# A change to a kernel

A Trainium2 kernel in Tile for eight cores. Each change is traced through the code before it is run; then its result is given, and at the end why.

## The inputs

From the reference program:

~~~python
D_MODEL = 2048
BATCH = 1
SEQ = 256
DEPTH = 1
GRID_W = 64
CTX_LEN = 256
HEAD_DIM = 128
N_HEADS = D_MODEL // HEAD_DIM
HEADS_A = N_HEADS // 2
HEADS_B = N_HEADS - HEADS_A
KV_A = 2
KV_B = 2
WINDOW = 128
BLOCK = 128
FFN_HIDDEN = -(-8 * D_MODEL // 768) * 256
ROPE_THETA = 10000.0
EPS = 1e-6
ATTN_SCALE = HEAD_DIM ** -0.5
DN_ALPHA = (2.0 * DEPTH) ** 0.25
DN_BETA = (8.0 * DEPTH) ** -0.25
QA_W = HEADS_A * HEAD_DIM
KA_W = KV_A * HEAD_DIM
QB_W = HEADS_B * HEAD_DIM
KB_W = KV_B * HEAD_DIM
IN_WIDTH = QA_W + 2 * KA_W + QB_W + 2 * KB_W
IN_SPLITS = [QA_W, QA_W + KA_W, QA_W + 2 * KA_W, QA_W + 2 * KA_W + QB_W, QA_W + 2 * KA_W + QB_W + KB_W]
MIX_WIDTH = QA_W + QB_W
kernel_name = 'hybrid_window_sink_global_qknorm_dit_layer'
_drawn_inputs = setup_float32
def setup_float32(seed: int = 0) -> dict:
    key = jax.random.key(0)
    ks = jax.random.split(key, 20)
    f32 = jnp.float32
    nrm = lambda k, shape, s: jax.random.normal(k, shape, f32) * s
    D, F, L = D_MODEL, FFN_HIDDEN, DEPTH
    return {
        'x': nrm(ks[0], (BATCH, SEQ, D), 1.0),
        'c': nrm(ks[1], (BATCH, D), 1.0),
        'ctx': nrm(ks[2], (BATCH, CTX_LEN, D), 1.0),
        'c_ctx': nrm(ks[3], (D,), 1.0),
        'w_ada': nrm(ks[4], (L, D, 6 * D), 0.3 * D ** -0.5),
        'b_ada': nrm(ks[5], (L, 6 * D), 0.02),
        'w_in': nrm(ks[6], (L, D, IN_WIDTH), D ** -0.5),
        'q_norm_g': 1.0 + nrm(ks[7], (L, HEAD_DIM), 0.02),
        'k_norm_g': 1.0 + nrm(ks[8], (L, HEAD_DIM), 0.02),
        'sink_logit': nrm(ks[9], (L, HEADS_A), 0.5),
        'w_out': nrm(ks[10], (L, MIX_WIDTH, D), DN_BETA * MIX_WIDTH ** -0.5),
        'ln1_g': 1.0 + nrm(ks[11], (L, D), 0.02),
        'ln1_b': nrm(ks[12], (L, D), 0.02),
        'w_gate': nrm(ks[13], (L, D, F), D ** -0.5),
        'w_up': nrm(ks[14], (L, D, F), D ** -0.5),
        'w_down': nrm(ks[15], (L, F, D), DN_BETA * F ** -0.5),
        'ln2_g': 1.0 + nrm(ks[16], (L, D), 0.02),
        'ln2_b': nrm(ks[17], (L, D), 0.02),
    }
def setup_float32(seed=0):
    import zlib
    import numpy as np
    out = dict(_drawn_inputs(seed))
    spreads = {}
    factors = {'ctx': 8.0,
     'c_ctx': 6.478,
     'b_ada': 7.828,
     'w_in': 3.805,
     'q_norm_g': 8.0,
     'k_norm_g': 8.0,
     'sink_logit': 8.0,
     'w_out': 3.706,
     'ln1_g': 7.826,
     'ln1_b': 8.156,
     'ln2_g': 8.492,
     'ln2_b': 8.223}
    for name, (base, spread) in spreads.items():
        noise = np.random.default_rng([zlib.crc32(name.encode()), seed]).standard_normal(out[name].shape)
        drawn = base * np.exp(spread * noise) if base else spread * noise
        out[name] = __import__('jax').numpy.asarray(drawn.astype(out[name].dtype))
    for name, factor in factors.items():
        out[name] = (out[name] * factor).astype(out[name].dtype)
    return out
def setup_inputs():
    return {k: jnp.asarray(v).astype(jnp.bfloat16) for k, v in setup_float32(0).items()}
~~~

## The kernel

This version passes the check below.

~~~python
import numpy as np
import ml_dtypes
from concourse import mybir
import concourse.bass as bass
from concourse.libnrt import PhysicalAddress
from concourse.kernels.custom_comms.operand import DstId, remote_transfer
from concourse.kernels.custom_comms.subchip_allgather import NODE, get_dma_mask_from_physical, plan
G8 = [list(range(8))]
BF = mybir.dt.bfloat16
F16 = mybir.dt.float16
F32 = mybir.dt.float32
ALU = mybir.AluOpType
ACT = mybir.ActivationFunctionType
AX = mybir.AxisListType
EPS = 1e-6
ALPHA = 2.0 ** 0.25
SCALE = 128 ** -0.5
ALL = ("core_a", "core_b", "hbm")
NEG = -1e30
AFTER = mybir.DependencyInfo(mybir.DependencyClass.Sync, mybir.DependencyReason.DATA)
def input_shard_spec():
    return {
        "x": (None, None, ALL),
        "ctx": (None, None, ALL),
        "w_out": (None, None, ALL),
        "w_gate": (None, None, ALL),
        "w_up": (None, None, ALL),
        "w_down": (None, ALL, None),
        "ln1_g": (None, ALL),
        "ln1_b": (None, ALL),
    }
def _consts():
    p = np.arange(128)
    R, q = p // 16, p % 16
    W = np.zeros((128, 136), np.float32)
    W[p, 7 + 8 * q] = 1.0
    E = np.zeros((128, 128), np.float32)
    E[p, q * 8 + R] = 1.0
    blk = (p[:, None] // 8 == p[None, :] // 8).astype(np.float32) / 8
    cl = np.concatenate([W, E, blk], 1).astype(ml_dtypes.bfloat16)
    inv = (10000.0 ** (-np.arange(0, 64, 2, dtype=np.float64) / 64))
    ang = np.arange(64)[None, :] * np.concatenate([inv] * 4)[:, None]
    ch = np.concatenate([np.cos(ang), np.sin(ang)], 1).astype(np.float16)
    cc = np.zeros((8, 128, 22), np.float32)
    for r in range(8):
        isB = float(r >= 4)
        cc[r, :, 0] = -0.5 * isB
        cc[r, :, 1] = isB
        for j in range(2):
            if r < 4:
                cc[r, :, 2 + 8 * j + 2 * r + j] = 1.0
        cc[r, :, 18] = NEG * isB
        cc[r, :, 19] = r % 2
        cc[r, :, 20] = (1 - isB) * (1 - r % 2)
        cc[r, :, 21] = (1 - isB) * (r % 2)
    return cl, ch, cc
def kernel(tc, ins, outs):
    with tc.manual_schedule():
        _body(tc, ins, outs)
def _body(tc, ins, outs):
    nc = tc.nc
    out = outs[0]
    cl_np, ch_np, cc_np = _consts()
    cl_d = nc.inline_tensor(cl_np, name="cl_d")
    ch_d = nc.inline_tensor(ch_np, name="ch_d")
    cc_d = nc.inline_tensor(cc_np, name="cc_d")
    with tc.sbuf_pool(name="sb", bufs=1) as sb, tc.sbuf_pool(name="tmp", bufs=2) as tmp, tc.psum_pool(
        name="ps", bufs=8
    ) as pp:
        def T(shape, dt, name, tag=None):
            return sb.tile(shape, dt, name=name, tag=tag or name)
        def PS(name, dt=F32):
            return pp.tile([128, 512 if dt == F32 else 1024], dt, tag="ps", name=name)
        def after(inst, *others):
            for o in others:
                tc.add_manual_dep(inst.ins, o.ins.name, AFTER, reason="order of the DMA queue")
        mm = nc.tensor.matmul
        ual = T([128, 8, 512], F16, "ual")
        krl = T([128, 8 * 516], F16, "krl")
        ua = yrl = ual
        kr = krl[:, 0:2048].rearrange("p (R f) -> p R f", R=8)
        za = [krl[:, 2064 * t : 2064 * t + 2064].rearrange("p (R f) -> p R f", R=8) for t in range(2)]
        yr = [[yrl[:, 4 * tt + fc] for fc in range(4)] for tt in range(2)]
        vr = T([128, 8, 256], F16, "vr")
        kf = T([128, 256], F16, "kf")
        vs = T([128, 256], F16, "vs")
        oa = [T([128, 8, 256], F16, "oa%d" % j) for j in range(2)]
        g2t = T([128, 8, 256], F16, "g2t")
        sta = T([128, 8, 4], F32, "sta")
        x1r = T([128, 2, 256], F16, "x1r")
        fal = T([128, 2, 8, 256], BF, "fal")
        fa = [fal[:, tt] for tt in range(2)]
        shared = [ual, krl, vr, kf, vs, *oa, g2t, sta, x1r, fal]
        pid = nc.sync.partition_id()
        xs = [T([128, 2, 256], BF, "xs%d" % s) for s in range(2)]
        c2 = T([128, 2, 16], BF, "c2")
        cb = T([128, 256], BF, "cb")
        ch = T([128, ch_np.shape[1]], F16, "ch")
        qkg = T([128, 2], BF, "qkg")
        sk = T([128, 8], BF, "sk")
        for dst, src in (
            (xs[0][:], ins["x"][0].rearrange("(a p) f -> p a f", p=128)),
            (xs[1][:], ins["ctx"][0].rearrange("(a p) f -> p a f", p=128)),
            (c2[:, 0, :], ins["c"][0].rearrange("(p k) -> p k", p=128)),
            (c2[:, 1, :], ins["c_ctx"].rearrange("(p k) -> p k", p=128)),
            (ch[:], ch_d[:, :]),
            (qkg[:, 0:1], ins["q_norm_g"][0].rearrange("(p o) -> p o", o=1)),
            (qkg[:, 1:2], ins["k_norm_g"][0].rearrange("(p o) -> p o", o=1)),
            (sk[:], ins["sink_logit"][:, :].to_broadcast([128, 8])),
        ):
            nc.scalar.dma_start(out=dst, in_=src)
        wa_v = ins["w_ada"][0].rearrange("(p k) n -> p k n", p=128)
        wa = [T([128, 16, 256], BF, "wa%d" % j) for j in range(4)]
        def load_ada(j, dst, h, n=2):
            w = 16 // n
            return nc.sync.dma_start(
                out=dst[:, w * h : w * h + w, :],
                in_=wa_v[:, w * h : w * h + w, bass.ds(pid * 256 + j * 2048, 256)],
            )
        load_ada(0, wa[0], 0)
        load_ada(0, wa[0], 1)
        b6 = T([128, 256], BF, "b6")
        nc.vector.memset(b6[:], 0.0)
        nc.sync.dma_start(out=b6[0:6, :],
                          in_=ins["b_ada"][0].rearrange("(j q) -> j q", j=6)[:, bass.ds(pid * 256, 256)])
        load_ada(1, wa[1], 0)
        load_ada(1, wa[1], 1)
        ccs = T([128, 22], F32, "ccs")
        nc.sync.dma_start(out=ccs[:], in_=cc_d[bass.ds(pid, 1)].rearrange("a p f -> (a p) f"))
        wi = ins["w_in"][0]
        wkv = T([128, 2, 2, 512], BF, "wkv")
        for ab, c0 in ((0, 1024), (1, 2560)):
            nc.sync.dma_start(
                out=wkv[:, :, ab, :],
                in_=wi[bass.ds(pid * 256, 256), c0 : c0 + 512].rearrange("(m t) n -> m t n", t=2),
            )
        wi_v = wi.rearrange("(R m t) n -> m t R n", m=128, t=2)
        wq = T([128, 2, 8, 256], BF, "wq")
        qoff = pid * 256 + (pid // 4) * 512
        nc.sync.dma_start(out=wq[:, 0], in_=wi_v[:, 0, :, bass.ds(qoff, 256)])
        cs = T([128, 2, 16], F16, "cs")
        nc.scalar.activation(cs[:], c2[:], ACT.Silu)
        nc.scalar.preload_act_table_set("natural_log_exp_and_others")
        identb = cb[:, 0:128]
        rotm = cb[:, 128:256]
        nc.gpsimd.memset(identb, 0.0)
        nc.gpsimd.affine_select(out=identb, in_=identb, compare_op=ALU.not_equal, fill=1.0, base=0,
                                pattern=[[-1, 128]], channel_multiplier=1)
        iv, rv = (a.rearrange("p (a h f) -> p a h f", a=2, h=2) for a in (identb, rotm))
        nc.gpsimd.tensor_scalar(rv[:, :, 0], iv[:, :, 1], -1.0, None, op0=ALU.mult)
        nc.gpsimd.tensor_copy(rv[:, :, 1], iv[:, :, 0])
        onesb = T([128, 128], BF, "onesb")[:]
        nc.vector.memset(onesb, 1.0)
        identh = T([128, 128], F16, "identh")[:]
        nc.vector.tensor_copy(identh, identb)
        epst = T([128, 1], F32, "epst")
        nc.vector.memset(epst[:], EPS)
        mhalf = T([128, 2], F32, "mhalf")
        nc.vector.memset(mhalf[:], -0.5)
        AG = dict(repeat="R p f -> S p R f")
        now = {}
        def send(dst, src, **pat):
            sem = now["sems"].pop(0)
            inc = now["cc"].remote_dma_broadcast_einops(dst, src, remote_sem=sem, **pat)
            return now["cc"].last_trigger, sem, inc, dst
        def pair_send(dst, src):
            sem = now["sems"].pop(0)
            same = plan(2, 0) == plan(2, 1)
            for arm in tc.SwitchCoreId([mybir.EngineType.Pool], n=NODE if same else 4 * NODE):
                me = plan(2, arm.node_id_4 & 1)[arm.pa.phys]
                (w,) = [w for w in me.writes if w.dst != me.phys]
                pa = PhysicalAddress.from_phys(w.dst)
                now["cc"].remote_dma_fused([remote_transfer(
                    dst_ids=[DstId(rid=pa.rid, pnc=pa.pnc)],
                    dma_engine_mask=get_dma_mask_from_physical(me.phys, w.dst) & 0xFFFF,
                    remote_sem=sem.sem, src=src, dst=dst)])
            return None, sem, 16, dst
        def arrive(s):
            now["cc"].wait_inc(s[1], s[2], acquire=[s[3]])
        with tc.collective(replica_groups=G8, shared_outs=[s[:] for s in shared], sems=27) as cc:
            now.update(cc=cc, sems=list(cc.sems))
            junk = cb[:, 0:256]
            def warm(n):
                ps = PS("warm")
                for _ in range(n):
                    mm(ps[:, 0:256], identb, junk, start=True, stop=True)
            xpv = []
            for s in range(2):
                xps = PS("xps", BF)
                xpv.append(xps[:, 0:512].rearrange("p (t n) -> p t n", t=2))
                for t in range(2):
                    for tt in range(2):
                        nc.tensor.transpose(
                            xpv[s][:, t, tt * 128 : tt * 128 + 128], xs[s][:, tt, t::2], identb
                        )
                if s == 0:
                    warm(6)
            ax = T([128, 2, 256], F32, "ax")
            nc.scalar.mul(ax[:], xpv[0], ALPHA)
            bps6 = PS("bps6", BF)
            for t in range(2):
                nc.tensor.transpose(bps6[:, 128 * t : 128 * t + 128], b6[:, t::2], identb)
            mps = PS("mps")
            first = True
            for j in range(2):
                for h in range(2):
                    for t in range(2):
                        for k in range(8 * h, 8 * h + 8):
                            c0 = (j * 2 + t) * 2
                            mm(mps[:, c0 : c0 + 2], wa[j][:, k, t::2], cs[:, :, k], start=first,
                               stop=(j == 1 and t == 1 and k == 15))
                            first = False
                    if (j, h) != (0, 0):
                        warm({(0, 1): 2, (1, 0): 5, (1, 1): 4}[j, h])
            badaf = T([128, 6, 2], F32, "badaf")
            nc.vector.tensor_copy(badaf[:].rearrange("p j t -> p t j"),
                                  bps6[:, 0:256].rearrange("p (t j) -> p t j", t=2)[:, :, 0:6])
            nc.vector.tensor_scalar(badaf[:, 1], badaf[:, 1], 1.0, None, op0=ALU.add)
            nc.vector.tensor_scalar(badaf[:, 4], badaf[:, 4], 1.0, None, op0=ALU.add)
            mods = T([128, 2, 2, 2], F32, "mods")
            nc.vector.tensor_tensor(
                mods[:], mps[:, 0:8].rearrange("p (j t c) -> p j t c", j=2, t=2),
                badaf[:, 0:2, :].unsqueeze(3).to_broadcast([128, 2, 2, 2]), op=ALU.add)
            cos2 = T([128, 2, 256], F16, "cos2")
            sin2 = T([128, 2, 256], F16, "sin2")
            for dst, c0 in ((cos2, 0), (sin2, 64)):
                for j in range(2):
                    nc.gpsimd.tensor_copy(dst[0:64, j].rearrange("p (a b) -> p a b", a=4),
                                          ch[0:64, c0 : c0 + 4].unsqueeze(2).to_broadcast([64, 4, 64]))
                    nc.gpsimd.tensor_copy(dst[64:128, j].rearrange("p (a b) -> p a b", a=4),
                                          ch[64:128, c0 : c0 + 64].unsqueeze(1).to_broadcast([64, 4, 64]))
            us = [T([128, 2, 256], F16, "us%d" % s) for s in range(2)]
            for t in range(2):
                made_u = nc.vector.tensor_scalar(us[0][:, t, :], xpv[0][:, t, :], mods[:, 1, t, 0:1], mods[:, 0, t, 0:1],
                                        op0=ALU.mult, op1=ALU.add)
                nc.scalar.activation(us[1][:, t, :], xpv[1][:, t, :], ACT.Identity,
                                     bias=mods[:, 0, t, 1:2], scale=mods[:, 1, t, 1:2])
            s_u = send(ua[:], us[0][:].rearrange("p t n -> p (t n)"), **AG)
            ksd = T([128, 4, 512], F16, "ksd", tag="wa0")
            vsd = T([128, 4, 4, 128], F16, "vsd", tag="wa1")
            for h in range(4):
                kp = PS("kp")
                for s in range(2):
                    for t in range(2):
                        mm(kp[:, 256 * s : 256 * s + 256], wkv[:, t, h // 2, (h % 2) * 128 : (h % 2) * 128 + 128],
                           us[s][:, t, :], start=(t == 0), stop=(t == 1))
                (nc.scalar.copy if h % 2 else nc.vector.tensor_copy)(ksd[:, h, :], kp[:])
            KV = dict(rearrange="R p S f -> S p R f")
            s_k = send(kr, ksd[:].rearrange("p h (d f) -> p (h d) f", d=2), **KV)
            for tk in range(4):
                vp = PS("vp")
                for t in range(2):
                    mm(vp[:], us[tk // 2][:, t, (tk % 2) * 128 : (tk % 2) * 128 + 128], wkv[:, t, :, 256:512],
                       start=(t == 0), stop=(t == 1))
                made_v = (nc.scalar.copy if tk % 2 else nc.vector.tensor_copy)(
                    vsd[:, :, tk, :], vp[:].rearrange("p (h d) -> p h d", h=4))
            s_v = send(vr[:], vsd[:].rearrange("p h (e k) d -> p (h e) (k d)", e=2), **KV)
            for s in (s_u, s_k, s_v):
                arrive(s)
            uav = ua[:].rearrange("p R (t n) -> p R t n", t=2)
            gate_on = [made_u]
            def load(out_, in_):
                d = nc.sync.dma_start(out=out_, in_=in_)
                if gate_on:
                    after(d, gate_on.pop())
            load(wq[:, 1], wi_v[:, 1, :, bass.ds(qoff, 256)])
            gate_on.append(made_v)
            l1 = T([128, 2, 2], BF, "l1")
            load(l1[:, 0, :], ins["ln1_g"][0].rearrange("(m t) -> m t", t=2))
            load(l1[:, 1, :], ins["ln1_b"][0].rearrange("(m t) -> m t", t=2))
            wa += [T([128, 16, 256], BF, "wa4", tag="wq"), T([128, 16, 256], BF, "wa5", tag="wa2")]
            def load_mod(j, dst, ks=((0, 8), (8, 16))):
                for a, b in ks:
                    load(dst[:, a:b, :], wa_v[:, a:b, bass.ds(pid * 256 + j * 2048, 256)])
            load_mod(2, wa[2])
            load_mod(4, wa[3], ((0, 4),))
            wo = T([128, 16, 256], BF, "wo")
            wo_v = ins["w_out"][0].rearrange("(h p) n -> p h n", p=128)
            mk = T([128, 2, 2, 128], BF, "mk")
            nc.gpsimd.memset(mk[:, 0], 0.0)
            for i, sgn in enumerate((1, -1)):
                nc.gpsimd.affine_select(out=mk[:, 0, i], in_=mk[:, 0, i], compare_op=ALU.is_ge, fill=NEG, base=0,
                                        pattern=[[-sgn, 128]], channel_multiplier=sgn)
            for s in (1, 0):
                nc.gpsimd.tensor_scalar(mk[:, s], mk[:, 0], ccs[:, 20 + s : 21 + s], None, op0=ALU.mult)
            geff = T([128, 2], F32, "geff")
            qkf = T([128, 2], F32, "qkf")
            nc.vector.tensor_copy(qkf[:], qkg[:])
            nc.vector.tensor_scalar(geff[:], qkf[:], -1.0, ccs[:, 1:2], op0=ALU.add, op1=ALU.mult)
            nc.vector.tensor_scalar(geff[:], geff[:], 1.0, None, op0=ALU.add)
            sinkt = T([128, 2, 8], F32, "sinkt")
            for j in range(2):
                nc.vector.tensor_tensor(sinkt[:, j, :], sk[:], ccs[:, 2 + 8 * j : 10 + 8 * j], op=ALU.mult)
            sinkv = T([128, 2], F32, "sinkv")
            nc.vector.tensor_reduce(sinkv[:], sinkt[:], axis=AX.X, op=ALU.add)
            nc.vector.tensor_scalar(sinkv[:], sinkv[:], ccs[:, 18:19], None, op0=ALU.add)
            nsink = T([128, 2], F32, "nsink")
            nc.vector.tensor_scalar(nsink[:], sinkv[:], -1.0, None, op0=ALU.mult)
            rotg = T([128, 2, 128], F16, "rotg")
            cosq = T([128, 512], F16, "cosq")
            cosk = T([128, 256], F16, "cosk")
            gk = T([128, 2], F32, "gk")
            nc.vector.tensor_tensor(gk[:, 1:2], geff[:, 1:2], ccs[:, 19:20], op=ALU.mult)
            nc.vector.tensor_tensor(gk[:, 0:1], geff[:, 1:2], gk[:, 1:2], op=ALU.subtract)
            nc.vector.tensor_scalar(rotg[:, 0, :], rotm, geff[:, 0:1], None, op0=ALU.mult)
            nc.vector.tensor_scalar(rotg[:, 1, :], rotm, gk[:, 0:1], None, op0=ALU.mult)
            nc.vector.tensor_scalar(cosq[:], cos2[:].rearrange("p a b -> p (a b)"), geff[:, 0:1], None, op0=ALU.mult)
            nc.vector.tensor_scalar(cosk[:], cos2[:, 0], gk[:, 0:1], gk[:, 1:2], op0=ALU.mult, op1=ALU.add)
            qps = [PS("qps%d" % j) for j in range(2)]
            def q_mm(t, j, rows=range(8)):
                for R in rows:
                    mm(qps[j][:, 0:256], wq[:, t, R, j * 128 : j * 128 + 128], uav[:, R, t, :],
                       start=(t == 0 and R == 0), stop=(t == 1 and R == 7))
            q_mm(0, 0)
            q_mm(0, 1)
            m2 = T([128, 2, 2], F32, "m2")
            def mod_mm(ps, w, a, b):
                for t in range(2):
                    for k in range(a, b):
                        mm(ps[:, t : t + 1], w[:, k, t::2], cs[:, 0, k : k + 1],
                           start=(t == 0 and k == 0), stop=(t == 1 and k == 15))
            def mod_add(ps, i, j):
                nc.vector.tensor_tensor(m2[:, i, :], ps[:, 0:2], badaf[:, j, :], op=ALU.add)
            qf = T([128, 512], F16, "qf")
            sinf = sin2[:].rearrange("p a b -> p (a b)")
            qsq = T([128, 512], BF, "qsq")
            ksq = T([128, 256], BF, "ksq")
            qg = T([128, 512], F16, "qg")
            kg = T([128, 512], F16, "kg")
            kh = T([128, 256], F16, "kh")
            vh = T([128, 256], F16, "vh")
            qt1 = T([128, 512], F16, "qt1")
            qt2 = T([128, 512], F16, "qt2")
            kt1 = T([128, 256], F16, "kt1")
            kt2 = T([128, 256], F16, "kt2")
            rq = T([128, 4], F32, "rq")
            rqs = T([128, 2, 4], F32, "rqs")
            krst = T([128, 512], F32, "krst")
            kps, vps = PS("kps"), PS("vps")
            def fold(dst, src, rows=range(8)):
                for R in rows:
                    mm(dst[:, 0:256], identh, src[:, R, :], start=(R == 0), stop=(R == 7))
            hx = slice(0, 256)
            kgh = kg[:, hx]
            fold(kps, kr)
            nc.scalar.activation(ksq[:], kps[:, 0:256], ACT.Square)
            nc.scalar.copy(kgh, kps[:, 0:256])
            q_mm(1, 0, range(5))
            kk = PS("kk")
            mm(kk[:, 256:512], onesb, ksq[:], start=True, stop=True)
            q_mm(1, 0, range(5, 6))
            mm(kk[:, 0:256], rotg[:, 1], kgh, start=True, stop=True)
            q_mm(1, 0, range(6, 8))
            nc.vector.tensor_tensor(kt1[:], kgh, cosk[:], op=ALU.mult)
            nc.scalar.activation(krst[:, hx], kk[:, 256:512], ACT.Ln, bias=epst[:], scale=1.0 / 128)
            nc.scalar.activation(krst[:, hx], krst[:, hx], ACT.Exp, scale=ccs[:, 0:1])
            nc.vector.tensor_tensor(kt2[:], kk[:, 0:256], sinf[:, hx], op=ALU.mult)
            nc.vector.tensor_tensor(kt1[:], kt1[:], kt2[:], op=ALU.add)
            made_kh = nc.vector.tensor_tensor(kh[:], kt1[:], krst[:, hx], op=ALU.mult)
            s_kf = pair_send(kf[:], kh[:])
            q_mm(1, 1)
            qss = PS("qss")
            for j in range(2):
                hj = slice(256 * j, 256 * j + 256)
                nc.scalar.copy(qg[:, hj], qps[j][:, 0:256])
                nc.scalar.activation(qsq[:, hj], qps[j][:, 0:256], ACT.Square)
                rps = PS("qrps")
                mm(rps[:, 0:256], rotg[:, 0], qg[:, hj], start=True, stop=True)
                for i in range(2 * j, 2 * j + 2):
                    mm(qss[:, i : i + 1], qsq[:, i * 128 : i * 128 + 128], onesb[:, 0:1], start=True, stop=True)
                fold(vps, vr, range(4 * j, 4 * j + 4))
                nc.vector.tensor_tensor(qt1[:, hj], qg[:, hj], cosq[:, hj], op=ALU.mult)
                nc.vector.tensor_tensor(qt2[:, hj], rps[:, 0:256], sinf[:, hj], op=ALU.mult)
                nc.vector.tensor_tensor(qf[:, hj], qt1[:, hj], qt2[:, hj], op=ALU.add)
            nc.scalar.activation(rq[:], qss[:, 0:4], ACT.Ln, bias=epst[:], scale=1.0 / 128)
            made_vh = nc.scalar.copy(vh[:], vps[:, 0:256])
            nc.scalar.activation(rq[:], rq[:], ACT.Exp, scale=ccs[:, 0:1])
            nc.vector.tensor_scalar(rqs[:, 1], rq[:], -SCALE, None, op0=ALU.mult)
            nc.vector.tensor_scalar(rqs[:, 0], rq[:], SCALE, None, op0=ALU.mult)
            s_vs = pair_send(vs[:], vh[:])
            arrive(s_kf)
            arrive(s_vs)
            gate_on.append(made_kh)
            load_mod(4, wa[3], ((4, 8),))
            load_mod(4, wa[3], ((8, 12),))
            gate_on.append(made_vh)
            load_mod(4, wa[3], ((12, 16),))
            for h in range(2):
                load(wo[:, 8 * h : 8 * h + 8], wo_v[:, 8 * h : 8 * h + 8])
            load_mod(3, wa[4], ((0, 8),))
            ls = [T([128, 2], F32, "ls%d" % j) for j in range(2)]
            es = [T([128, 2], F32, "es%d" % j) for j in range(2)]
            nb = [T([128, 2], F32, "nb%d" % j) for j in range(2)]
            P = [T([128, 512], F16, "P%d" % i) for i in range(4)]
            dgl = [T([128, 2, 128], F16, "dgl%d" % j) for j in range(2)]
            os_ = [T([128, 256], F16, "os%d" % j) for j in range(2)]
            rlb = [T([128, 256], F32, "rlb%d" % j, tag="qt2" if j else "krst") for j in range(2)]
            pts = [T([128, 4, 256], F16, "pts%d" % j) for j in range(2)]
            pt = {}
            sps = []
            s_o = []
            for i in range(4):
                sp = PS("sps")
                sps.append(sp)
                w0 = 128 * (1 - i % 2)
                for s, k_ in enumerate((kh, kf)):
                    c0 = 256 * s
                    mm(sp[:, c0 : c0 + 256], qf[:, i * 128 : i * 128 + 128], k_[:], start=True, stop=False)
                    mm(sp[:, c0 + w0 : c0 + w0 + 128], identb, mk[:, s, i % 2, :], start=False, stop=True)
            modp = [PS("mod")]
            mod_mm(modp[0], wa[2], 0, 16)
            warm(2)
            modp.append(PS("mod"))
            mod_mm(modp[1], wa[3], 0, 8)
            scr = [qsq, T([128, 512], BF, "scr", tag="cosq")]
            def pmax(i):
                j, qt = i // 2, i % 2
                nc.vector.tensor_scalar(scr[i % 2][:], sps[i][:], rqs[:, 1, i : i + 1], nsink[:, j : j + 1],
                                        op0=ALU.mult, op1=ALU.min, accum_out=nb[j][:, qt : qt + 1])
            def pexp(i):
                j, qt = i // 2, i % 2
                nc.scalar.activation(P[i][:], sps[i][:], ACT.Exp, bias=nb[j][:, qt : qt + 1],
                                     scale=rqs[:, 0, i : i + 1], accum_out=ls[j][:, qt : qt + 1])
            def flip(i):
                j, qt = i // 2, i % 2
                for kt in range(4):
                    if qt == 0 and kt % 2 == 0:
                        pt[j, kt // 2] = PS("pt%d" % (kt // 2), F16)
                    c0 = (kt % 2) * 256 + qt * 128
                    nc.tensor.transpose(pt[j, kt // 2][:, c0 : c0 + 128], P[i][:, kt * 128 : kt * 128 + 128], identh)
            def dsum(j):
                nc.vector.tensor_tensor(ls[j][:], ls[j][:], es[j][:], op=ALU.add)
                nc.vector.reciprocal(ls[j][:], ls[j][:])
            def ddiag(j):
                for qt in range(2):
                    nc.vector.tensor_scalar(dgl[j][:, qt], identh, ls[j][:, qt : qt + 1], None, op0=ALU.mult)
            def spread(j):
                rp = PS("rp")
                mm(rp[:, 0:256], onesb, dgl[j][:].rearrange("p a b -> p (a b)"), start=True, stop=True)
                nc.scalar.copy(rlb[j][:], rp[:, 0:256])
            def sink(j):
                nc.scalar.activation(es[j][:], nb[j][:], ACT.Exp, bias=sinkv[:, j : j + 1])
            def pv(j):
                ops = PS("ops")
                for kt in range(4):
                    mm(ops[:, 0:256], (vh, vs)[kt // 2][:, (kt % 2) * 128 : (kt % 2) * 128 + 128], pts[j][:, kt, :], start=(kt == 0), stop=(kt == 3))
                return ops
            def o_send(j, ops):
                made = nc.vector.tensor_tensor(os_[j][:], ops[:, 0:256], rlb[j][:], op=ALU.mult)
                s_o.append(send(oa[j][:], os_[j][:], **AG))
                return made
            def p_copy(j, h, copy):
                copy(pts[j][:, 2 * h : 2 * h + 2].rearrange("p a b -> p (a b)"), pt[j, h][:, 0:512])
            for i in range(2):
                pmax(i)
                pexp(i)
            sink(0)
            pmax(2)
            pexp(2)
            flip(0)
            flip(1)
            warm(3)
            pmax(3)
            p_copy(0, 0, nc.scalar.copy)
            p_copy(0, 1, nc.vector.tensor_copy)
            pexp(3)
            sink(1)
            flip(2)
            warm(2)
            dsum(0)
            ddiag(0)
            mod_add(modp[0], 0, 2)
            ops0 = pv(0)
            spread(0)
            mod_mm(modp[1], wa[3], 8, 16)
            flip(3)
            warm(6)
            dsum(1)
            gate_on.append(o_send(0, ops0))
            load_mod(3, wa[4], ((8, 9),))
            p_copy(1, 0, nc.scalar.copy)
            ddiag(1)
            p_copy(1, 1, nc.vector.tensor_copy)
            spread(1)
            ops1 = pv(1)
            made_o = o_send(1, ops1)
            mod_add(modp[1], 1, 4)
            nc.scalar.preload_act_table_set("silu_and_others")
            for s in s_o:
                arrive(s)
            wgA = [T([128, 2, 8, 256], BF, "wgA%d" % s, tag="wa%d" % s) for s in range(2)]
            wgB = [T([128, 2, 8, 448], BF, "wgB%d" % s) for s in range(2)]
            def load_gu(dst, c0, w, t, which=(0, 1), rows=slice(0, 8)):
                for s in which:
                    nm = ("w_gate", "w_up")[s]
                    load(dst[s][:, t, rows],
                         ins[nm][0].rearrange("(R m t) n -> m t R n", m=128, t=2)[:, t, rows, c0 : c0 + w])
            gate_on.append(made_o)
            load_mod(3, wa[4], ((9, 12), (12, 16)))
            load_gu(wgA, 0, 256, 0, (0,))
            load_gu(wgA, 0, 256, 0, (1,), slice(0, 2))
            wd = T([128, 6, 2048], BF, "wd")
            nc.gpsimd.memset(wd[64:128, 5, :], 0.0)
            shp = PS("mod")
            mod_mm(shp, wa[4], 0, 8)
            warm(5)
            l1f = T([128, 2, 2], F32, "l1f")
            nc.vector.tensor_copy(l1f[:], l1[:])
            av = T([128, 2], F32, "av")
            ga = T([128, 2], F32, "ga")
            bv = T([128, 2], F32, "bv")
            zs = T([128, 2, 258], F16, "zs")
            axa = T([128, 2, 256], F32, "axa", tag="krst")
            nc.vector.tensor_tensor(av[:], l1f[:, 0], m2[:, 1], op=ALU.mult)
            nc.vector.tensor_tensor(ga[:], av[:], m2[:, 0], op=ALU.mult)
            nc.vector.tensor_tensor(bv[:], l1f[:, 1], m2[:, 1], op=ALU.mult)
            nc.vector.tensor_tensor(bv[:], bv[:], badaf[:, 3, :], op=ALU.add)
            nc.vector.tensor_scalar(zs[:, :, 256:257], av[:].unsqueeze(2), -1.0, None, op0=ALU.mult)
            for t in range(2):
                nc.scalar.mul(axa[:, t], ax[:, t], av[:, t : t + 1])
            yps = [PS("yps%d" % t) for t in range(2)]
            def w_out_mm(j, t):
                for R in range(8):
                    mm(yps[t][:, 0:256], wo[:, 2 * R + j, t::2], oa[j][:, R, :],
                       start=(j == 0 and R == 0), stop=(j == 1 and R == 7))
            w_out_mm(0, 0)
            w_out_mm(0, 1)
            w_out_mm(1, 0)
            mod_mm(shp, wa[4], 8, 12)
            mod_mm(shp, wa[4], 12, 16)
            w_out_mm(1, 1)
            z = T([128, 2, 256], F16, "z", tag="pts0")
            z2 = T([128, 2, 256], BF, "z2", tag="pts1")
            def z_eval(dst, t, g, a):
                return nc.vector.scalar_tensor_tensor(
                    dst, yps[t][:, 0:256], g[:, t : t + 1], a[:, t], op0=ALU.mult, op1=ALU.add)
            g1v = m2[:, 0]
            z_eval(zs[:, 0, 0:256], 0, ga, axa)
            made_c = nc.vector.tensor_tensor(zs[:, :, 257:258], shp[:, 0:2].unsqueeze(2), bv[:].unsqueeze(2), op=ALU.add)
            s_z = [send(za[0], zs[:, 0], **AG)]
            z_eval(z[:, 0], 0, g1v, ax)
            nc.scalar.activation(z2[:, 0], z[:, 0], ACT.Square)
            made_z1 = z_eval(zs[:, 1, 0:256], 1, ga, axa)
            s_z.append(send(za[1], zs[:, 1], **AG))
            z_eval(z[:, 1], 1, g1v, ax)
            nc.scalar.activation(z2[:, 1], z[:, 1], ACT.Square)
            warm(5)
            stp = PS("stp")
            for i, src in enumerate((z, z2)):
                for tt in range(2):
                    for t in range(2):
                        c0 = i * 2 + tt
                        mm(stp[:, c0 : c0 + 1], src[:, t, tt * 128 : tt * 128 + 128], onesb[:, 0:1],
                           start=(t == 0), stop=(t == 1))
            sts = T([128, 4], F32, "sts")
            made_st = nc.vector.tensor_copy(sts[:], stp[:, 0:4])
            s_st = send(sta[:], sts[:], **AG)
            for s in (*s_z, s_st):
                arrive(s)
            gate_on.append(made_c)
            load_gu(wgA, 0, 256, 0, (1,), slice(2, 8))
            gate_on.append(made_st)
            halves = [slice(0, 4), slice(4, 8)]
            for s in range(2):
                for rows in halves:
                    load_gu(wgA, 0, 256, 1, (s,), rows)
            for s in range(2):
                for rows in halves:
                    load_gu(wgB, 256, 448, 0, (s,), rows)
            load_gu(wgB, 256, 448, 1)
            load_mod(5, wa[5])
            hTl = [T([128, 2, 256], F16, "hT%d" % i, tag=g) for i, g in enumerate(("qt1", "qt2", "qf"))]
            hT = [hTl[i // 2][:, i % 2] for i in range(6)]
            def load_wd(fc):
                f_ = slice(512 * fc, 512 * fc + 512)
                load(wd[:, 0:5, f_], ins["w_down"][0][0:640, f_].rearrange("(k p) n -> p k n", p=128))
            load(wd[0:64, 5, :], ins["w_down"][0][640:704, :])
            nc.vector.memset(hT[5][64:128, :], 0.0)
            for fc in range(3):
                load_wd(fc)
            cl = T([128, cl_np.shape[1]], BF, "cl")
            Wsel = cl[:, 0:136]
            Esel = cl[:, 136:264]
            l2 = T([128, 2, 256], BF, "l2")
            last_loads = [(cl[:], cl_d[:, :])]
            for i, nm in enumerate(("ln2_g", "ln2_b")):
                last_loads.append((l2[:, i, :], ins[nm][:, :].rearrange("o (c f) -> o c f", c=8).to_broadcast([16, 8, 256])))
            mrb = T([128, 512], F32, "mrb", tag="krst")
            mu_b = mrb[:, 0:256]
            rs_b = mrb[:, 256:512]
            x1h = T([128, 2, 256], F16, "x1h", tag="qg")
            def x1_pool():
                x1 = T([128, 2, 256], F32, "x1", tag="ax")
                l1a = T([128, 2, 2], F32, "l1a")
                nc.gpsimd.tensor_scalar(l1a[:], l1f[:], ALPHA, None, op0=ALU.mult)
                for t in range(2):
                    nc.gpsimd.tensor_tensor(x1[:, t], z[:, t], mu_b, op=ALU.subtract)
                    nc.gpsimd.tensor_tensor(x1[:, t], x1[:, t], rs_b, op=ALU.mult)
                    nc.gpsimd.tensor_scalar(
                        x1h[:, t], x1[:, t], l1a[:, 0, t : t + 1], l1a[:, 1, t : t + 1], op0=ALU.mult, op1=ALU.add
                    )
            def x1_send():
                xtp = PS("xtp", F16)
                xtv = xtp[:, 0:512].rearrange("p (a t m) -> p a t m", a=2, t=2)
                for t in range(2):
                    for tt in range(2):
                        nc.tensor.transpose(xtv[:, tt, t, :], x1h[:, t, tt * 128 : tt * 128 + 128], identh)
                x1s = T([128, 2, 256], F16, "x1s", tag="kg")
                nc.scalar.copy(x1s[:].rearrange("p a (m t) -> p a t m", t=2), xtv)
                arrive(send(x1r[:], x1s[:], rearrange="R (S p) t f -> S (R p) t f"))
            def g2_send():
                gps = PS("gps")
                for t in range(2):
                    for k in range(16):
                        mm(gps[:, t : t + 1], wa[5][:, k, t::2], cs[:, 0, k : k + 1], start=(t == 0 and k == 0),
                           stop=(t == 1 and k == 15))
                g2c = T([128, 2], F32, "g2c")
                gd = T([128, 2, 128], F16, "gd")
                nc.vector.tensor_tensor(g2c[:], gps[:, 0:2], badaf[:, 5, :], op=ALU.add)
                for t in range(2):
                    nc.vector.tensor_scalar(gd[:, t, :], identh, g2c[:, t : t + 1], None, op0=ALU.mult)
                yield
                grp = PS("grp")
                mm(grp[:, 0:256], onesb, gd[:].rearrange("p t m -> p (t m)"), start=True, stop=True)
                g2s = T([128, 256], F16, "g2s")
                made_g2 = nc.scalar.copy(g2s[:].rearrange("p (m t) -> p t m", t=2),
                                         grp[:, 0:256].rearrange("p (t m) -> p t m", t=2))
                arrive(send(g2t[:], g2s[:], **AG))
                gate_on.append(made_g2)
                load_wd(3)
                for a in last_loads:
                    load(*a)
            def ln1_early():
                st = T([128, 4], F32, "st")
                nc.vector.tensor_reduce(st[:], sta[:].rearrange("p R c -> p c R"), axis=AX.X, op=ALU.add)
                nc.vector.tensor_scalar(st[:], st[:], 1.0 / 2048, None, op0=ALU.mult)
                var = T([128, 2], F32, "var")
                nc.vector.tensor_tensor(var[:], st[:, 0:2], st[:, 0:2], op=ALU.mult)
                nc.vector.tensor_tensor(var[:], st[:, 2:4], var[:], op=ALU.subtract)
                nc.vector.tensor_scalar(var[:], var[:], EPS, None, op0=ALU.add)
                nc.gpsimd.tensor_tensor(st[:, 2:4], var[:], mhalf[:], op=ALU.pow)
                sd = T([128, 4, 128], F16, "sd", tag="qsq")
                for i in range(4):
                    nc.vector.tensor_scalar(sd[:, i, :], identh, st[:, i : i + 1], None, op0=ALU.mult)
                return sd
            def ln1_bcast():
                bps = PS("bps")
                mm(bps[:], onesb, sd[:].rearrange("p a b -> p (a b)"), start=True, stop=True)
                nc.vector.tensor_copy(mrb[:], bps[:])
            wgL = T([128, 2, 8, 128], BF, "wgL")
            def products(blocks):
                parts = []
                for i in blocks:
                    if i == 5:
                        parts.append((i, [PS("gp")], [lambda t, R: wgL[:, t, R, :]]))
                    else:
                        w_, c0 = (wgA, 128 * i) if i < 2 else (wgB, 128 * i - 256)
                        parts.append((i, [PS("gp"), PS("up")], [
                            lambda t, R, s=s, w_=w_, c0=c0: w_[s][:, t, R, c0 : c0 + 128] for s in range(2)]))
                return parts
            def acc(t, ps, f):
                for R in range(8):
                    mm(ps[:, 0:258], f(t, R), za[t][:, R, :], start=(t == 0 and R == 0), stop=(t == 1 and R == 7))
            def first_half(parts):
                for s in range(2):
                    for i, pss, fs in parts:
                        if s < len(pss):
                            acc(0, pss[s], fs[s])
            def second_half(parts):
                for i, pss, fs in parts:
                    for ps, f in zip(pss, fs):
                        acc(1, ps, f)
                    run(block_evac(i, pss[0], pss[-1]))
            def run(g):
                for _ in g:
                    pass
            def block_evac(i, gp, up):
                w = 64 if i == 5 else 128
                u0 = 64 if i == 5 else 0
                us_ = slice(u0, u0 + w)
                t1 = tmp.tile([128, 256], F32, name="ft1")
                sg = tmp.tile([128, 256], F32, name="fsg")
                t3 = tmp.tile([128, 256], F32, name="ft3")
                gB = tmp.tile([128, 2], F32, name="gB")
                nc.scalar.copy(gB[0:w], gp[0:w, 256:258])
                nc.vector.scalar_tensor_tensor(
                    t1[0:w], mu_b[0:w], gp[0:w, 256:257], gp[0:w, 0:256], op0=ALU.mult, op1=ALU.add)
                yield
                nc.vector.tensor_tensor(t1[0:w], t1[0:w], rs_b[0:w], op=ALU.mult)
                nc.scalar.activation(sg[0:w], t1[0:w], ACT.Silu, bias=gB[0:w, 1:2])
                yield
                nc.vector.scalar_tensor_tensor(
                    t3[us_], mu_b[us_], up[us_, 256:257], up[us_, 0:256], op0=ALU.mult, op1=ALU.add)
                yield
                (nc.gpsimd if i in (2, 3, 5) else nc.vector).tensor_tensor(t3[us_], t3[us_], rs_b[us_], op=ALU.mult)
                yield
                if i == 5:
                    t4 = tmp.tile([128, 256], F32, name="ft4", bufs=1)
                    nc.vector.tensor_scalar(t4[0:w], t3[us_], up[us_, 257:258], None, op0=ALU.add)
                    nc.vector.tensor_tensor(hT[i][0:w, :], t4[0:w], sg[0:w], op=ALU.mult)
                else:
                    nc.vector.scalar_tensor_tensor(
                        hT[i][0:w, :], t3[0:w], up[0:w, 257:258], sg[0:w], op0=ALU.add, op1=ALU.mult)
            sd = ln1_early()
            pa = products((0, 1))
            first_half(pa)
            for _, pss, fs in pa:
                acc(1, pss[0], fs[0])
            ln1_bcast()
            for i, pss, fs in pa:
                acc(1, pss[1], fs[1])
                run(block_evac(i, *pss))
            x1_pool()
            def side_by_side(t):
                for s in range(2):
                    nc.gpsimd.tensor_copy(wgL[:, t, :, s * 64 : s * 64 + 64], wgB[s][:, t, :, 384:448])
            pb = products((2, 3, 4))
            first_half(pb)
            side_by_side(0)
            x1_send()
            pc = products((5,))
            first_half(pc)
            side_by_side(1)
            second_half(pb[:1])
            (i3, ps3, f3), (i5, ps5, f5), (i4, ps4, f4) = pb[1], pc[0], pb[2]
            for ps, f in zip(ps3, f3):
                acc(1, ps, f)
            e3 = block_evac(i3, *ps3)
            for _ in range(4):
                next(e3)
            g2 = g2_send()
            next(g2)
            run(e3)
            acc(1, ps5[0], f5[0])
            next(g2, None)
            e5 = block_evac(i5, ps5[0], ps5[0])
            next(e5)
            next(e5)
            acc(1, ps4[0], f4[0])
            next(e5)
            next(e5)
            e4 = block_evac(i4, *ps4)
            next(e4)
            next(e4)
            acc(1, ps4[1], f4[1])
            run(e5)
            run(e4)
            nc.scalar.preload_act_table_set("natural_log_exp_and_others")
            s_y = [[], []]
            def down(tiles, at=None, between=None):
                done = 0
                dps = [PS("dp") for _ in tiles]
                for ks in ((0, 1, 2, 3), (5,), (4,)):
                    for (tt, fc), dp in zip(tiles, dps):
                        for k in ks:
                            mm(dp[:], hT[k][:, tt * 128 : tt * 128 + 128], wd[:, k, fc * 512 : fc * 512 + 512],
                               start=(k == 0), stop=(k == 4))
                            done += 1
                            if done == at:
                                between()
                for (tt, fc), dp in zip(tiles, dps):
                    ys = tmp.tile([128, 512], F16, name="ys", bufs=3)
                    nc.vector.tensor_tensor(ys[:], dp[:], g2t[:, 2 * fc : 2 * fc + 2, :].rearrange("p r f -> p (r f)"), op=ALU.mult)
                    s_y[tt].append(send(yr[tt][fc], ys[:], rearrange="R (S p) f -> S (R p) f"))
            def down_last(tt, fc, h):
                dp = PS("dp")
                for k in range(6):
                    c0 = fc * 512 + h * 256
                    mm(dp[:, 0:256], hT[k][:, tt * 128 : tt * 128 + 128], wd[:, k, c0 : c0 + 256],
                       start=(k == 0), stop=(k == 5))
                ys = tmp.tile([128, 256], F16, name="ysh")
                nc.vector.tensor_tensor(ys[:], dp[:, 0:256], g2t[:, 2 * fc + h, :], op=ALU.mult)
                s_y[tt].append(send(yr[tt][fc][:, 256 * h : 256 * h + 256], ys[:], rearrange="R (S p) f -> S (R p) f"))
            def own_sum(tt):
                for s in s_y[tt]:
                    arrive(s)
                Z = PS("Z")
                mm(Z[:, 0:256], Esel, x1r[:, tt, :], start=True, stop=False)
                for c in range(8):
                    c0 = (c % 2) * 256
                    mm(Z[:, 0:256], Wsel[:, 7 - c : 135 - c], yr[tt][c // 2][:, c0 : c0 + 256],
                       start=False, stop=(c == 7))
                return Z
            def own_stats(Z):
                b6s = tmp.tile([128, 6], F32, name="b6s")
                ba = tmp.tile([128, 2], F32, name="ba")
                nc.vector.bn_stats(out=b6s[:], in_=Z[:, 0:256])
                nc.vector.bn_aggr(out=ba[:], in_=b6s[:])
                nc.vector.scalar_tensor_tensor(ba[:, 1:2], ba[:, 0:1], ba[:, 0:1], ba[:, 1:2], op0=ALU.mult, op1=ALU.add)
                return ba
            def own_norm(Z, ba):
                s2p = PS("s2p")
                mm(s2p[:, 0:2], blkf[:], ba[:], start=True, stop=True)
                f1 = tmp.tile([128, 256], F32, name="f1")
                fo = tmp.tile([128, 256], BF, name="fo")
                ms = tmp.tile([128, 1], F32, name="ms")
                nc.vector.tensor_scalar(ms[:], s2p[:, 0:1], s2p[:, 0:1], s2p[:, 1:2], op0=ALU.mult, op1=ALU.subtract)
                nc.scalar.activation(ms[:], ms[:], ACT.Ln, bias=epst[:], scale=-1.0)
                nc.scalar.activation(ms[:], ms[:], ACT.Exp, scale=-0.5)
                nc.vector.scalar_tensor_tensor(f1[:], Z[:, 0:256], s2p[:, 0:1], l2[:, 0, :], op0=ALU.subtract, op1=ALU.mult)
                nc.vector.scalar_tensor_tensor(fo[:], f1[:], ms[:], l2[:, 1, :], op0=ALU.mult, op1=ALU.add)
                return fo
            ov = out[0].rearrange("(a S p) (c f) -> a (p c) S f", a=2, S=8, c=8)
            def own_out(tt, fo, pieces):
                w = 128 // pieces
                got = []
                for i in range(pieces):
                    got.append(send(fa[tt][w * i : w * i + w], fo[w * i : w * i + w], **AG))
                    if i < pieces - 1:
                        yield
                for i, s in enumerate(got):
                    arrive(s)
                    (nc.scalar if i % 2 else nc.sync).dma_start(
                        out=ov[tt][w * i : w * i + w], in_=fa[tt][w * i : w * i + w])
            blkf = T([128, 128], F32, "blkf")
            down(((0, 0), (0, 1), (1, 0)))
            down(((0, 2),))
            down(((0, 3),))
            nc.scalar.copy(blkf[:], cl[:, 264:392])
            first = {}
            def sum0():
                first["Z"] = own_sum(0)
                first["ba"] = own_stats(first["Z"])
            def norm0():
                first["out"] = own_out(0, own_norm(first["Z"], first["ba"]), 2)
                next(first["out"])
            down(((1, 1),), 5, sum0)
            down(((1, 2),), 4, norm0)
            for h in range(2):
                down_last(1, 3, h)
            next(first["out"], None)
            Z1 = own_sum(1)
            for _ in own_out(1, own_norm(Z1, own_stats(Z1)), 4):
                pass
~~~

## The check

Each version is built for the chip and then run in the instruction-level simulator with its race detector on. The run must end, and the outputs must be finite and agree with the reference within bounds. A version can fail by a data race, a semaphore race, a deadlock, NaN or inf, wrong values, a read of memory that it has not written, or a refusal by the build. The simulator fills memory that was never written with NaN and refuses most reads of bytes that still belong to an earlier tile. Tile gives a tile its slot at its first write; tiles of one tag take their slots in the order in which the code first writes them, while other ready work may be reordered; a deadlock over slots is found when the kernel is built.

## Change 1, to the kernel above

~~~diff
--- before.py
+++ after.py
@@ -788,7 +788,7 @@
                 nc.vector.bn_aggr(out=ba[:], in_=b6s[:])
                 nc.vector.scalar_tensor_tensor(ba[:, 1:2], ba[:, 0:1], ba[:, 0:1], ba[:, 1:2], op0=ALU.mult, op1=ALU.add)
                 return ba
-            def own_norm(Z, ba):
+            def own_norm(Z, ba, eng):
                 s2p = PS("s2p")
                 mm(s2p[:, 0:2], blkf[:], ba[:], start=True, stop=True)
                 f1 = tmp.tile([128, 256], F32, name="f1")
@@ -798,7 +798,7 @@
                 nc.scalar.activation(ms[:], ms[:], ACT.Ln, bias=epst[:], scale=-1.0)
                 nc.scalar.activation(ms[:], ms[:], ACT.Exp, scale=-0.5)
                 nc.vector.scalar_tensor_tensor(f1[:], Z[:, 0:256], s2p[:, 0:1], l2[:, 0, :], op0=ALU.subtract, op1=ALU.mult)
-                nc.vector.scalar_tensor_tensor(fo[:], f1[:], ms[:], l2[:, 1, :], op0=ALU.mult, op1=ALU.add)
+                eng.scalar_tensor_tensor(fo[:], f1[:], ms[:], l2[:, 1, :], op0=ALU.mult, op1=ALU.add)
                 return fo
             ov = out[0].rearrange("(a S p) (c f) -> a (p c) S f", a=2, S=8, c=8)
             def own_out(tt, fo, pieces):
@@ -822,7 +822,7 @@
                 first["Z"] = own_sum(0)
                 first["ba"] = own_stats(first["Z"])
             def norm0():
-                first["out"] = own_out(0, own_norm(first["Z"], first["ba"]), 2)
+                first["out"] = own_out(0, own_norm(first["Z"], first["ba"], nc.gpsimd), 2)
                 next(first["out"])
             down(((1, 1),), 5, sum0)
             down(((1, 2),), 4, norm0)
@@ -830,5 +830,5 @@
                 down_last(1, 3, h)
             next(first["out"], None)
             Z1 = own_sum(1)
-            for _ in own_out(1, own_norm(Z1, own_stats(Z1)), 4):
+            for _ in own_out(1, own_norm(Z1, own_stats(Z1), nc.vector), 4):
                 pass
~~~

### Trace

1. Hunks in order.
 - `own_norm(Z, ba, eng)` gains a parameter.
 - The last op of `own_norm` becomes `eng.scalar_tensor_tensor(fo[:], f1[:], ms[:], l2[:, 1, :], ...)`. It touches SBUF tiles `f1`, `fo`, `ms`, `l2` and no PSUM bank.
 - `norm0` passes `nc.gpsimd`.
 - The closing call for `Z1` passes `nc.vector`. No tag, shape, index or semaphore count changes.

2. Names and callers. `own_norm` is called twice, in `norm0` and in the last loop, and both now give three arguments. `nc` is in scope from `nc = tc.nc`. In `own_norm(Z1, own_stats(Z1), nc.vector)` the stats run first as an argument, the same as before. The tile-1 path emits identical instructions.

3. Operand memories for the Pool call. GpSimd may not touch PSUM, so each operand is checked. `f1 = tmp.tile([128, 256], F32)` comes from `tmp`, an SBUF pool. `fo` is `tmp` [128,256] BF. `ms` is `tmp` [128,1] F32. `l2 = T([128, 2, 256], BF, "l2")` is in `sb`. The PSUM readers `s2p[:, 0:1]` and `Z[:, 0:256]` occur in the preceding ops, which stay on `nc.vector`. PSUM never reaches GpSimd.

4. Shapes and dtypes: in0 is [128,256] F32, the scalar [128,1] F32, in1 [128,256] BF and the output [128,256] BF. Mixed F32/BF16 inputs already occur on this engine in part: `x1_pool` runs `tensor_tensor(x1[:, t], z[:, t], mu_b)` with F16 and F32 inputs, and a `tensor_scalar` with two [128,1] pointer scalars and F16 output. Is `scalar_tensor_tensor` itself accepted on Pool? No printed line uses it there, and the Trainium skill does not say. The arithmetic (`mult` then `add`, SBUF only) is ordinary elementwise work. This remains a residual build risk, not a finding.

5. Who writes the operands before Pool reads them? `f1` is written by VectorE in the line above. `ms` is written by VectorE and then twice by ScalarE (`Ln`, `Exp`). `l2` comes from `last_loads`, issued in `g2_send` by `for a in last_loads: load(*a)` on the sync queue. That generator is finished by `next(g2, None)` before any `down`. `l2[:, i, :]` is loaded for i=1 with "ln2_b" over 128 partitions (16·8). All are tile accesses, so Pool's waits on Vector, Scalar and the DMA are generated from the access history.

6. After the write: `own_out(0, fo, 2)` has w=64. The first trip sends `fo[0:64]` and yields; the second, after both `down_last` calls, sends `fo[64:128]`. The send is started from Pool, and its DMA reads `fo` through separate hardware. Pool's program order alone would not prove the bytes had landed, since a completion gates only what waits on its semaphore. `send` passes `fo` as the source of `remote_dma_broadcast_einops`, so the read-after-write is in Tile's history, and Tile makes all semaphores. The code inside that helper is not printed. For the second piece, the same producer has already been waited for.

7. Could Pool now block in a cycle? Program order on Pool around `norm0` is: the send for (1,1), `arrive`s of `s_y[0]` from `sum0`, the new op, the send of `fo[0:64]`, then the send for (1,2). `sum0` runs at done==5 of `down(((1, 1),), 5, ...)`, before that call's own send. Corrected order is thus: arrives of `s_y[0]`, send (1,1), new op, send `fo[0:64]`, send (1,2). The new op waits for `f1` and `ms`, which depend on `Z`, `s2p`, `blkf` and `ba`. All those are issued earlier on PE, Vector and Scalar. The first send already needed `fo`, hence those same values, so Pool waited at this point before too. No cycle closes.

8. Slots: `tmp` has bufs=2. `f1`, `fo`, `ms` are each allocated twice in all, once for tile 0 and once for tile 1. The second `f1` takes the second slot and does not overwrite the one Pool is reading. `ysh` and `ys` have their own tags.

9. Collisions with VectorE: the next Vector work is the `ys` multiply from PSUM `dp` with `g2t`. The shared SBUF port pair is a lock and costs time only. Cross-core Pool ordering: the new op's inputs come from Vector, Scalar and DMA, not from a preceding Pool op in other partitions. `fa` arrivals keep their semaphore list, with 2 and 4 pieces unchanged, so the count against `sems=27` stays.

10. Numerics: f1·ms + l2 is taken in fp32 and rounded to bf16, and `Exp` keeps `ms` the same. Any rounding difference is at bf16 scale or below.

11. Weighing: the riskiest access is the remote send reading `fo[0:64]` just written by Pool itself. It is closed by `send(fa[tt][w * i : w * i + w], fo[w * i : w * i + w], **AG)`, which names `fo` as a tracked source. Next is acceptance of the opcode on Pool by the build. No fault was found, so the forecast is a pass, with a build refusal as the main alternative.

Verdict before the run: it passes the check (chance of passing: 79 in 100).

### Result

The version was refused by the build.

~~~text
ValueError: I-1535: Engine Pool is invalid for TensorScalarPtr instruction. Must be DVE. A scalar_tensor_tensor runs only on the Vector engine (DVE), and the compiler refuses the program. Use nc.vector.scalar_tensor_tensor
~~~

## Trying a fix

The message says that a `scalar_tensor_tensor`, built as TensorScalarPtr, is invalid on Pool and must run on DVE. Step 4 left this open as a risk. The changed line `eng.scalar_tensor_tensor(fo[:], f1[:], ms[:], l2[:, 1, :], ...)` receives `nc.gpsimd` from `norm0`, so tile 0 emits the refused form; tile 1 passes `nc.vector` and is legal. No other printed line gives this opcode to Pool. A repair has to compute `f1` times `ms` plus `l2` on Pool with forms the kernel already runs there. `x1_pool` has both: `tensor_scalar` with pointer scalars and `tensor_tensor`. Sending tile 0 back to `nc.vector` would undo the change, while splitting the op for both tiles would needlessly alter tile 1.

~~~diff
--- before.py
+++ after.py
@@ -789,5 +789,5 @@
                 nc.vector.scalar_tensor_tensor(ba[:, 1:2], ba[:, 0:1], ba[:, 0:1], ba[:, 1:2], op0=ALU.mult, op1=ALU.add)
                 return ba
-            def own_norm(Z, ba, eng):
+            def own_norm(Z, ba, on_pool):
                 s2p = PS("s2p")
                 mm(s2p[:, 0:2], blkf[:], ba[:], start=True, stop=True)
@@ -799,5 +799,9 @@
                 nc.scalar.activation(ms[:], ms[:], ACT.Exp, scale=-0.5)
                 nc.vector.scalar_tensor_tensor(f1[:], Z[:, 0:256], s2p[:, 0:1], l2[:, 0, :], op0=ALU.subtract, op1=ALU.mult)
-                eng.scalar_tensor_tensor(fo[:], f1[:], ms[:], l2[:, 1, :], op0=ALU.mult, op1=ALU.add)
+                if on_pool:
+                    nc.gpsimd.tensor_scalar(f1[:], f1[:], ms[:], None, op0=ALU.mult)
+                    nc.gpsimd.tensor_tensor(fo[:], f1[:], l2[:, 1, :], op=ALU.add)
+                else:
+                    nc.vector.scalar_tensor_tensor(fo[:], f1[:], ms[:], l2[:, 1, :], op0=ALU.mult, op1=ALU.add)
                 return fo
             ov = out[0].rearrange("(a S p) (c f) -> a (p c) S f", a=2, S=8, c=8)
@@ -823,5 +827,5 @@
                 first["ba"] = own_stats(first["Z"])
             def norm0():
-                first["out"] = own_out(0, own_norm(first["Z"], first["ba"], nc.gpsimd), 2)
+                first["out"] = own_out(0, own_norm(first["Z"], first["ba"], True), 2)
                 next(first["out"])
             down(((1, 1),), 5, sum0)
@@ -831,4 +835,4 @@
             next(first["out"], None)
             Z1 = own_sum(1)
-            for _ in own_out(1, own_norm(Z1, own_stats(Z1), nc.vector), 4):
+            for _ in own_out(1, own_norm(Z1, own_stats(Z1), False), 4):
                 pass
~~~

Tile 0 now uses only opcodes that Pool already runs in `x1_pool`, and every operand is in SBUF. The product stays in the F32 tile `f1`, so only the final write rounds to bf16. Both Pool ops cover the same 128 partitions, and no tile or semaphore is added. The remaining risk is the F32 plus BF `tensor_tensor` with BF output, and the send that reads a tile Pool has just written; both look small. Chance of passing: 91 in 100.

The patched version passed the check.

The run confirms that the build accepts both Pool operations and that the outputs stay within bounds; it does not show that they match the fused form bit for bit, and the patched version was not run on a chip. The patch cures the fault for the check and keeps tile 0's last step on Pool. It gives up the single fused instruction there: the product is now written back to `f1` and read again.

## Why change 1 failed

Which engines accept an instruction is a rule of its own, apart from where its operands lie, and here it comes from the build's message. Before the change the last operation of `own_norm` was written with `nc.vector` for both tiles, so the form was legal wherever it stood. The call for `Z1` kept that engine and stayed legal.

On a chip. The build refuses this version, so no program exists and nothing reaches a chip.

The trace in hindsight. Step 4 asked the right question, "Is `scalar_tensor_tensor` itself accepted on Pool?", and then left it as "a residual build risk, not a finding". It leaned on "ordinary elementwise work" on SBUF operands, which does not establish acceptance. Step 11 then ranked the remote send of `fo[0:64]` as riskier, although the build's acceptance was the open point.

The printed code gave a strong hint. Before the change, every `scalar_tensor_tensor` in it is on `nc.vector`. `x1_pool`, which needs a multiply and an add by per-partition scalars, uses only `tensor_tensor` and `tensor_scalar` on `nc.gpsimd`. In `block_evac` the engine choice `(nc.gpsimd if i in (2, 3, 5) else nc.vector)` stands before a `tensor_tensor`, while the fused operations around it stay on `nc.vector`. The parallels cited in step 4 were other instructions; the patched version is built from those and passes.

Step 7 also lists the `arrive` calls in Pool's program order. `cc.wait_inc` by default executes nothing and holds no engine; this core's later accesses to the acquired buffers wait. Its conclusion that no cycle closes does not depend on those entries. The memory check in step 3 holds, but it settles only the PSUM rule.

To carry over. When a change moves an operation to another engine, check that this very instruction is accepted there, apart from its operands' memories and types. A `scalar_tensor_tensor` is accepted only on the Vector engine, even where `tensor_tensor` and `tensor_scalar` pass on GpSimd.
